# Prologue reordering around the first RMS norm, with a two-slot accumulator for the adaLN projections

A Trainium2 kernel in raw Bass, reviewed for correctness before it was run.

## The reference

~~~python
import math
import jax, jax.numpy as jnp
from jax import lax
import numpy as np
D_MODEL = 1024
BATCH = 1
SEQ = 256
DEPTH = 2
CHUNK = 64
Q_BLOCK = 128
A_HEADS = 8
A_HEAD_DIM = 64
IDX_HEADS = 4
IDX_DIM = 64
TOPK_MAX = 256
B_HEADS = 4
B_HEAD_DIM = 64
C_HEADS = 8
C_HEAD_DIM = 64
REL_BUCKETS = 32
REL_MAX_DIST = 128
D_FF = 2816
N_EXPERTS = 8
TOP_K_EXPERTS = 2
D_FF_EXPERT = 3584
EPS = 1e-6
SUBLN_EPS = 1e-5
A_WIDTH = A_HEADS * A_HEAD_DIM
B_WIDTH = B_HEADS * 2 * B_HEAD_DIM
C_WIDTH = C_HEADS * C_HEAD_DIM
BRANCH_WIDTHS = (A_WIDTH, B_WIDTH, C_WIDTH)
MIX_WIDTH = A_WIDTH + B_WIDTH + C_WIDTH
N_BRANCHES = 3
IN_SIZES = (A_WIDTH, A_WIDTH, A_WIDTH,
            IDX_HEADS * IDX_DIM, IDX_DIM, IDX_HEADS,
            B_WIDTH, B_WIDTH, B_WIDTH,
            C_WIDTH, C_WIDTH, C_WIDTH,
            N_BRANCHES * D_MODEL)
IN_WIDTH = sum(IN_SIZES)
N_DENSE = (DEPTH + 1) // 2
N_MOE = DEPTH // 2
kernel_name = "hybrid_dsa_diff_stickbreak_moe_block"
def rmsnorm(x, g, eps=EPS):
    x32 = x.astype(jnp.float32)
    y = x32 * lax.rsqrt(jnp.mean(x32 * x32, axis=-1, keepdims=True) + eps)
    return y.astype(x.dtype) * g
def rel_bucket(rel):
    half = REL_BUCKETS // 2
    max_exact = half // 2
    bucket = jnp.where(rel > 0, half, 0)
    n = jnp.abs(rel)
    nf = jnp.maximum(n, 1).astype(jnp.float32)
    large = max_exact + (jnp.log(nf / max_exact) / math.log(REL_MAX_DIST / max_exact)
                         * (half - max_exact)).astype(jnp.int32)
    large = jnp.minimum(large, half - 1)
    return bucket + jnp.where(n < max_exact, n, large)
def dsa_mixer(q, k, v, qi, ki, wi, bias_tab):
    bsz, s_len = q.shape[0], q.shape[1]
    topk = min(TOPK_MAX, s_len // 4)
    n_blk = s_len // CHUNK
    key_pos = jnp.arange(s_len)
    scale = A_HEAD_DIM ** -0.5
    def block(i):
        t0 = i * CHUNK
        qb = lax.dynamic_slice_in_dim(q, t0, CHUNK, axis=1)
        qib = lax.dynamic_slice_in_dim(qi, t0, CHUNK, axis=1)
        wib = lax.dynamic_slice_in_dim(wi, t0, CHUNK, axis=1)
        dots = jnp.einsum('bqhd,bsd->bqhs', qib, ki) * (IDX_DIM ** -0.5)
        score = jnp.einsum('bqh,bqhs->bqs', wib, jax.nn.relu(dots)).astype(jnp.float32)
        limit = t0 + CHUNK
        score = jnp.where((key_pos < limit)[None, None, :], score, -jnp.inf)
        _, sel = lax.top_k(score, topk)
        valid = sel < limit
        k_sel = jax.vmap(lambda kk, ii: kk[ii])(k, sel)
        v_sel = jax.vmap(lambda vv, ii: vv[ii])(v, sel)
        qpos = t0 + jnp.arange(CHUNK)
        bias = bias_tab[rel_bucket(sel - qpos[None, :, None])]
        logits = jnp.einsum('bqhd,bqkhd->bhqk', qb, k_sel).astype(jnp.float32) * scale
        logits = logits + jnp.transpose(bias, (0, 3, 1, 2)).astype(jnp.float32)
        logits = jnp.where(valid[:, None], logits, -jnp.inf)
        p = jax.nn.softmax(logits, axis=-1).astype(v.dtype)
        o = jnp.einsum('bhqk,bqkhd->bqhd', p, v_sel)
        return o.reshape(bsz, CHUNK, A_WIDTH)
    out = lax.map(block, jnp.arange(n_blk))
    return jnp.moveaxis(out, 0, 1).reshape(bsz, s_len, A_WIDTH)
def diff_mixer(q, k, v, lam, lam_init, subln_g, bias_tab):
    bsz, s_len = q.shape[0], q.shape[1]
    n_blk = s_len // Q_BLOCK
    key_pos = jnp.arange(s_len)
    scale = B_HEAD_DIM ** -0.5
    def block(i):
        t0 = i * Q_BLOCK
        qb = lax.dynamic_slice_in_dim(q, t0, Q_BLOCK, axis=1)
        qpos = t0 + jnp.arange(Q_BLOCK)
        logits = jnp.einsum('bqhmd,bshmd->bhmqs', qb, k).astype(jnp.float32) * scale
        bias = bias_tab[rel_bucket(key_pos[None, :] - qpos[:, None])]
        bias = jnp.transpose(bias, (2, 0, 1)).astype(jnp.float32)
        mask = (key_pos[None, :] // CHUNK) <= (qpos[:, None] // CHUNK)
        logits = jnp.where(mask, logits + bias[None, :, None], -jnp.inf)
        p = jax.nn.softmax(logits, axis=-1)
        attn = (p[:, :, 0] - lam * p[:, :, 1]).astype(v.dtype)
        o = jnp.einsum('bhqs,bshe->bqhe', attn, v)
        o = rmsnorm(o, subln_g, SUBLN_EPS) * (1.0 - lam_init)
        return o.reshape(bsz, Q_BLOCK, B_WIDTH)
    out = lax.map(block, jnp.arange(n_blk))
    return jnp.moveaxis(out, 0, 1).reshape(bsz, s_len, B_WIDTH)
def stickbreak_mixer(q, k, v):
    bsz, s_len = q.shape[0], q.shape[1]
    n_blk = s_len // Q_BLOCK
    key_pos = jnp.arange(s_len)
    scale = C_HEAD_DIM ** -0.5
    def block(i):
        t0 = i * Q_BLOCK
        qb = lax.dynamic_slice_in_dim(q, t0, Q_BLOCK, axis=1)
        qpos = t0 + jnp.arange(Q_BLOCK)
        z = jnp.einsum('bqhd,bshd->bhqs', qb, k).astype(jnp.float32) * scale
        strict = key_pos[None, :] < qpos[:, None]
        log_1mb = jnp.where(strict, jax.nn.log_sigmoid(-z), 0.0)
        between = lax.cumsum(log_1mb, axis=3, reverse=True) - log_1mb
        w = jnp.where(strict, jnp.exp(jax.nn.log_sigmoid(z) + between), 0.0)
        o = jnp.einsum('bhqs,bshd->bqhd', w.astype(v.dtype), v)
        return o.reshape(bsz, Q_BLOCK, C_WIDTH)
    out = lax.map(block, jnp.arange(n_blk))
    return jnp.moveaxis(out, 0, 1).reshape(bsz, s_len, C_WIDTH)
def swiglu(h, w1, w3, w2):
    return (jax.nn.silu(h @ w1) * (h @ w3)) @ w2
def moe_swiglu(h, w_r, b_r, w1, w3, w2):
    logits = (h @ w_r).astype(jnp.float32) + b_r
    top_val, top_idx = lax.top_k(logits, TOP_K_EXPERTS)
    top_w = jax.nn.softmax(top_val, axis=-1)
    combine = jnp.sum(jax.nn.one_hot(top_idx, N_EXPERTS, dtype=jnp.float32)
                      * top_w[..., None], axis=-2).astype(h.dtype)
    out = jnp.zeros_like(h)
    for e in range(N_EXPERTS):
        out = out + combine[..., e:e + 1] * swiglu(h, w1[e], w3[e], w2[e])
    return out
def setup_inputs(seed: int = 0) -> dict:
    key = jax.random.key(seed)
    ks = jax.random.split(key, 24)
    nrm = jax.random.normal
    f32 = jnp.float32
    w_br = jnp.concatenate(
        [nrm(ks[7 + j], (DEPTH, w, D_MODEL), f32) * w ** -0.5 for j, w in enumerate(BRANCH_WIDTHS)],
        axis=1)
    return {
        "x": nrm(ks[0], (BATCH, SEQ, D_MODEL), f32),
        "c": nrm(ks[1], (BATCH, D_MODEL), f32),
        "w_ada": nrm(ks[2], (DEPTH, D_MODEL, 6 * D_MODEL), f32) * 0.5 * D_MODEL ** -0.5,
        "b_ada": nrm(ks[3], (DEPTH, 6 * D_MODEL), f32) * 0.02,
        "norm1_g": 1.0 + 0.02 * nrm(ks[4], (DEPTH, D_MODEL), f32),
        "norm2_g": 1.0 + 0.02 * nrm(ks[5], (DEPTH, D_MODEL), f32),
        "w_in": nrm(ks[6], (DEPTH, D_MODEL, IN_WIDTH), f32) * D_MODEL ** -0.5,
        "w_br": w_br,
        "w_out": nrm(ks[10], (DEPTH, D_MODEL, D_MODEL), f32) * D_MODEL ** -0.5,
        "rel_bias": nrm(ks[11], (REL_BUCKETS, A_HEADS + B_HEADS), f32) * 0.5,
        "lam_params": nrm(ks[12], (DEPTH, 4, B_HEAD_DIM), f32) * 0.1,
        "subln_g": 1.0 + 0.02 * nrm(ks[13], (DEPTH, 2 * B_HEAD_DIM), f32),
        "ffn_w1": nrm(ks[14], (N_DENSE, D_MODEL, D_FF), f32) * D_MODEL ** -0.5,
        "ffn_w3": nrm(ks[15], (N_DENSE, D_MODEL, D_FF), f32) * D_MODEL ** -0.5,
        "ffn_w2": nrm(ks[16], (N_DENSE, D_FF, D_MODEL), f32) * D_FF ** -0.5,
        "router_w": nrm(ks[17], (N_MOE, D_MODEL, N_EXPERTS), f32) * D_MODEL ** -0.5,
        "router_b": nrm(ks[18], (N_MOE, N_EXPERTS), f32) * 0.01,
        "moe_w1": nrm(ks[19], (N_MOE, N_EXPERTS, D_MODEL, D_FF_EXPERT), f32) * D_MODEL ** -0.5,
        "moe_w3": nrm(ks[20], (N_MOE, N_EXPERTS, D_MODEL, D_FF_EXPERT), f32) * D_MODEL ** -0.5,
        "moe_w2": nrm(ks[21], (N_MOE, N_EXPERTS, D_FF_EXPERT, D_MODEL), f32) * D_FF_EXPERT ** -0.5,
        "final_g": 1.0 + 0.02 * nrm(ks[22], (D_MODEL,), f32),
    }
def reference(x, c, w_ada, b_ada, norm1_g, norm2_g, w_in, w_br, w_out, rel_bias,
              lam_params, subln_g, ffn_w1, ffn_w3, ffn_w2, router_w, router_b,
              moe_w1, moe_w3, moe_w2, final_g):
    bsz, s_len = x.shape[0], x.shape[1]
    in_offsets = [int(o) for o in np.cumsum(IN_SIZES)[:-1]]
    br_offsets = [int(o) for o in np.cumsum(BRANCH_WIDTHS)[:-1]]
    bias_a = rel_bias[:, :A_HEADS]
    bias_b = rel_bias[:, A_HEADS:]
    for l in range(DEPTH):
        mod = jax.nn.silu(c) @ w_ada[l] + b_ada[l]
        sh1, sc1, g1, sh2, sc2, g2 = jnp.split(mod[:, None, :], 6, axis=-1)
        h = rmsnorm(x, norm1_g[l]) * (1.0 + sc1) + sh1
        parts = jnp.split(h @ w_in[l], in_offsets, axis=-1)
        (qa, ka, va, qi, ki, wi, qb, kb, vb, qc, kc, vc, gl) = parts
        o_a = dsa_mixer(qa.reshape(bsz, s_len, A_HEADS, A_HEAD_DIM),
                        ka.reshape(bsz, s_len, A_HEADS, A_HEAD_DIM),
                        va.reshape(bsz, s_len, A_HEADS, A_HEAD_DIM),
                        qi.reshape(bsz, s_len, IDX_HEADS, IDX_DIM), ki,
                        wi * IDX_HEADS ** -0.5, bias_a)
        lam_init = 0.8 - 0.6 * math.exp(-0.3 * l)
        lp = lam_params[l].astype(jnp.float32)
        lam = jnp.exp(jnp.sum(lp[0] * lp[1])) - jnp.exp(jnp.sum(lp[2] * lp[3])) + lam_init
        o_b = diff_mixer(qb.reshape(bsz, s_len, B_HEADS, 2, B_HEAD_DIM),
                         kb.reshape(bsz, s_len, B_HEADS, 2, B_HEAD_DIM),
                         vb.reshape(bsz, s_len, B_HEADS, 2 * B_HEAD_DIM),
                         lam, lam_init, subln_g[l], bias_b)
        o_c = stickbreak_mixer(qc.reshape(bsz, s_len, C_HEADS, C_HEAD_DIM),
                               kc.reshape(bsz, s_len, C_HEADS, C_HEAD_DIM),
                               vc.reshape(bsz, s_len, C_HEADS, C_HEAD_DIM))
        gates = jax.nn.sigmoid(gl.reshape(bsz, s_len, N_BRANCHES, D_MODEL))
        w_rows = jnp.split(w_br[l], br_offsets, axis=0)
        merged = (gates[:, :, 0] * (o_a @ w_rows[0])
                  + gates[:, :, 1] * (o_b @ w_rows[1])
                  + gates[:, :, 2] * (o_c @ w_rows[2]))
        x = x + g1 * (merged @ w_out[l])
        h2 = rmsnorm(x, norm2_g[l]) * (1.0 + sc2) + sh2
        j = l // 2
        if l % 2 == 0:
            f = swiglu(h2, ffn_w1[j], ffn_w3[j], ffn_w2[j])
        else:
            f = moe_swiglu(h2, router_w[j], router_b[j], moe_w1[j], moe_w3[j], moe_w2[j])
        x = x + g2 * f
    return rmsnorm(x, final_g)
_drawn_inputs = setup_inputs
def setup_inputs(seed=0):
    import zlib
    import numpy as np
    out = dict(_drawn_inputs(seed))
    spreads = {}
    factors = {'norm1_g': 4.492,
     'norm2_g': 2.927,
     'lam_params': 3.734,
     'subln_g': 7.828,
     'router_b': 23.502,
     'final_g': 7.994}
    for name, (base, spread) in spreads.items():
        noise = np.random.default_rng([zlib.crc32(name.encode()), seed]).standard_normal(out[name].shape)
        drawn = base * np.exp(spread * noise) if base else spread * noise
        out[name] = __import__('jax').numpy.asarray(drawn.astype(out[name].dtype))
    for name, factor in factors.items():
        out[name] = (out[name] * factor).astype(out[name].dtype)
    return out
~~~

## The kernel before

This version passed the check below.

Parts that the change does not touch are left out, as marked.

~~~python
import math
from contextlib import ExitStack
import numpy as np
import concourse.bass as bass
from concourse import mybir
F32 = mybir.dt.float32
F32R = mybir.dt.float32r
I32 = mybir.dt.int32
U32 = mybir.dt.uint32
ACT = mybir.ActivationFunctionType
ALU = mybir.AluOpType
AX_X = mybir.AxisListType.X
P = 128
D = 1024
S = 256
NT = S // P
KD = D // P
L = 2
CHUNK = 64
TOPK = min(256, S // 4)
HEADS = 8
BHEADS = 4
HD = 64
IDX_HEADS = 4
SCALE = HD ** -0.5
BUCKETS, MAX_DIST = 32, 128
F_DENSE, F_MOE, EXPERTS = 2816, 3584, 8
FB = 256
NF_DENSE, NF_MOE = F_DENSE // FB, F_MOE // FB
MAX_JOBS = EXPERTS + (2 * S) // (P + 1)
EPS, SUB_EPS = 1e-6, 1e-5
NEG = -1.0e30
TAKEN = -3.0e38
HT = 2048
RAW, HI, LO = 6, 3, 2
JOB_LO = 3
IN_OFF = [0, 512, 1024, 1536, 1860, 2372, 2884, 3396, 3908, 4420] + [4932 + 512 * u for u in range(6)]
UNIT = P + S
REL = 384
# ... lines 40 to 49 left out
ADA = ([(0, n) for n in range(10)] + [(1, n) for n in (0, 1, 2, 3, 6, 7, 8, 9)]
       + [(0, 10), (0, 11), (1, 4), (1, 5), (1, 10), (1, 11)])
ADA_FIRST, ADA_STORED = 4, {0: 20, 1: 24}
def mixer_hts(l):
    hts = [("in", l, n, half) for n in range(10) for half in range(2)]
    for u in range(6):
        hts += [("in", l, 10 + u, 0), ("in", l, 10 + u, 1), ("br", l, u // 2, u % 2)]
    return hts + [("out", l, n, half) for n in range(2) for half in range(2)]
def ada_after(l, y):
    if 30 <= y < 34:
# ... lines 60 to 63 left out
def plan():
    g, s, at_g, at_s, order = 0, 0, {}, {}, []
    def put(key):
        nonlocal g, s
        at_g[key] = g
        g += 1
        if key[0] != "ada":
            at_s[key] = s
            s += 1
        order.append(key)
    base = {}
    for m in range(ADA_FIRST):
        for half in range(2):
            put(("ada", m, half))
    for l in range(L):
        for y, ht in enumerate(mixer_hts(l)):
            put(ht)
            for m, half in ada_after(l, y):
# ... lines 82 to 87 left out
AT_G, AT_S, FFN_BASE, ORDER = plan()
KEY_AT = {g: key for key, g in AT_G.items()}
JOB_SIXES = 3 * NF_MOE // 6
# ... lines 91 to 98 left out
def reuses(g, ring):
    return not isinstance(g[1], int) or count_of(g) >= ring
def blk(base, pairs=0):
    return (base, pairs)
def number(f):
    return f[0] + 2 * f[1]
# ... lines 105 to 114 left out
def bank_plan():
    ready, free, first = [], [], {}
    signals = 0
    def put(key, name, counts, last_ht=None):
        nonlocal signals
        first[key] = len(free)
        for i, n in enumerate(counts):
            free.append((name, n))
# ... lines 123 to 127 left out
    for l in range(L):
        put(("norm", l, 0), "h_ready", [8 * l + k + 1 for k in range(4)])
        for n in range(10):
            put(("in", l, n), "act_emptied", [32 * l + 2 * n + j + 1 for j in range(2)], ("in", l, n, 1))
# ... lines 132 to 135 left out
        for n in range(2):
            put(("out", l, n), "x_added", [8 * l + 2 * n + t + 1 for t in range(2)], ("out", l, n, 1))
        put(("norm", l, 1), "h_ready", [8 * l + 4 + k + 1 for k in range(4)])
    return ready, free, first
READY, FREE, FIRST_R = bank_plan()
UNITS = [("i", h) for h in range(4)] + [("a", h) for h in range(8)] + [("b", h) for h in range(8)] + [("c", h) for h in range(8)]
NU = len(UNITS)
SLOTS = ([(None, 1)] * 8
# ... lines 144 to 162 left out
def build(nc, x, c, w_ada, b_ada, norm1_g, norm2_g, w_in, w_br, w_out, rel_bias, lam_params, subln_g, ffn_w1,
          ffn_w3, ffn_w2, router_w, router_b, moe_w1, moe_w3, moe_w2, final_g, out, rel_rows, rel_skew):
    with ExitStack() as ctx:
        def sb(name, shape, dt=F32):
            return ctx.enter_context(nc.sbuf_tensor(name, shape, dt))
        def sem(name):
            return ctx.enter_context(nc.semaphore(name))
# ... lines 170 to 176 left out
        xs = sb("xs", [P, NT, D])
        xn = sb("xn", [P, NT, D])
        qk = sb("qk", [P, 2, 2, 4, S])
        vv = sb("vv", [P, 2, NT, 512])
        qi = sb("qi", [P, 2, S])
        ki = sb("ki", [P, S])
        wi = sb("wi", [P, NT, IDX_HEADS])
        bias = sb("bias", [P, HEADS + BHEADS, S])
        cmask = sb("cmask", [P, S])
        amask = sb("amask", [P, UNIT])
        gate = sb("gate", [P, NT, 512])
        gate_flat = gate[:, :, :].rearrange("p t n -> p (t n)")
        grow = sb("grow", [P, D])
        work = sb("work", [P, 6, UNIT])
        pt = sb("pt", [P, 2, UNIT])
        ada_acc = sb("ada_acc", [P, 512])
        ident = sb("ident", [P, P])
        ones = sb("ones", [P, P])
        before = sb("before", [P, P])
        ramp = sb("ramp", [P, P])
        vec_rows, c_rows = gate_flat[:, 384:512], gate_flat[0:KD, 512:640]
        rel_row = gate_flat[0:HEADS + BHEADS, 0:REL]
        vec_cols = sb("vec_cols", [P, P])
        sub = sb("sub", [P, L, 2 * HD])
        sub_flat = sub[:, :, :].rearrange("p l n -> p (l n)")
        ob = amask[:, 0:S].rearrange("p (t n) -> p t n", t=NT)
        wi_t = pt[:, 0, 0:S]
        tab = sb("tab", [HEADS + BHEADS, BUCKETS])
        small = sb("small", [P, 512])
        cut = [0]
        def vec(n):
# ... lines 208 to 250 left out
        ps = [ctx.enter_context(nc.psum_tensor(f"ps{i}", [P, 512], F32)) for i in range(8)]
        MISC, TP, OB = 3, 6, 7
# ... lines 253 to 279 left out
        ssq_ready = sem("ssq_ready")
        xn_ready = sem("xn_ready")
        h_ready, h_hi, h_lo = sem("h_ready"), sem("h_hi"), sem("h_lo")
        logits_ready = sem("logits_ready")
# ... lines 284 to 325 left out
        block = ctx.enter_context(nc.Block())
        def source(key):
            if key[0] == "ada":
                l, n = ADA[key[1]]
                return w_ada[l, key[2] * 512:key[2] * 512 + 512, n * 512:n * 512 + 512]
            kind, l, n, m = key
            if kind == "in":
                return w_in[l, m * 512:m * 512 + 512, IN_OFF[n]:IN_OFF[n] + 512]
# ... lines 334 to 337 left out
        def _(sp):
            def load(key):
                g = AT_G[key]
                slot = g % RAW
                before_it = KEY_AT[g - RAW] if g - RAW in KEY_AT else None
# ... lines 343 to 348 left out
                dst = raw[:, slot].rearrange("p (k n) -> p k n", k=4)
                src = source(key).rearrange("(k p) n -> p k n", p=P)
                for h in range(2):
                    sp.dma_start(dst[:, 2 * h:2 * h + 2], src[:, 2 * h:2 * h + 2]).then_inc(raw_in[slot], 16)
            def feed_forward(g0, s0, w1, w3, w2, nf, sixes=0):
# ... lines 354 to 356 left out
                def w13(n, f, half, more=0):
                    room(n, more)
                    slot = (g0 + n) % RAW
                    dst = raw[:, slot].rearrange("p (k w n) -> p k w n", k=4, w=2)
                    for w, wt in enumerate((w1, w3)):
                        src = wt[half * 512:half * 512 + 512, bass.ts(f, FB)].rearrange("(k p) n -> p k n", p=P)
                        sp.dma_start(dst[:, :, w], src).then_inc(raw_in[slot], 16)
                def w2_part(n, f, more=0):
# ... lines 365 to 390 left out
            for key in ORDER:
                if key[0] != "ffn":
                    load(key)
                else:
                    sp.wait_ge(ada_used, 2 * ADA_STORED[key[1]])
                    if key[1] == 0:
                        feed_forward(*FFN_BASE[0], ffn_w1[0], ffn_w3[0], ffn_w2[0], NF_DENSE)
# ... lines 398 to 408 left out
        def _(pool):
            pool.dma_start(tab[:, :], rel_bias.rearrange("b h -> h b"), allow_slow_non_contiguous=True).then_inc(tab_in, 16)
            pool.dma_start(qk_flat[:, 0:512], lam_params.rearrange("l v n -> (l v n)").partition_broadcast(P)).then_inc(lam_in, 16)
            pool.dma_start(sub_flat, subln_g.rearrange("l n -> (l n)").partition_broadcast(P)).then_inc(sub_in, 16)
            pool.dma_start(grow[:, :], b_ada[0, 2 * D:3 * D].partition_broadcast(P)).then_inc(grow_in, 16)
            pool.dma_start(rw[:, :, :], router_w[0].rearrange("(k p) e -> p k e", p=P)).then_inc(rw_in, 16)
            pool.dma_start(rb, router_b[0].partition_broadcast(P)).then_inc(rb_in, 16)
            pool.memset(ones[:, :], 1.0).then_inc(pool_step, 1)
            pool.memset(cmask[:, :], 0.0).then_inc(pool_step, 1)
            pool.memset(rel_row[:, REL - 1:REL], 0.0).then_inc(pool_step, 1)
            pool.wait_ge(pool_step, 3)
            pool.affine_select(out=ident[:, :], in_=ones[:, :], compare_op=ALU.is_equal, fill=0.0, base=0,
                               pattern=[[-1, P]], channel_multiplier=1).then_inc(consts, 1)
            pool.affine_select(out=before[:, :], in_=ones[:, :], compare_op=ALU.is_gt, fill=0.0, base=0,
                               pattern=[[1, P]], channel_multiplier=-1).then_inc(consts, 1)
            pool.iota(ramp[:, :], pattern=[[1, P]], base=0, channel_multiplier=0,
                      allow_small_or_imprecise_dtypes=True).then_inc(consts, 1)
            pool.wait_ge(tab_in, 16)
            runs = bucket_runs()
# ... lines 428 to 458 left out
        def _(act):
# ... lines 460 to 464 left out
            def split_hi(g, s):
# ... lines 466 to 468 left out
                act.activation(hi[:, slot_of(s, HI)], raw[:, slot_of(g, RAW)], ACT.Copy).then_inc(hi_ready, 1)
            def split(key):
                split_hi(nth(AT_G[key]), nth(AT_S[key]))
            def norm(n):
                for t in range(NT):
                    if n:
# ... lines 475 to 562 left out
            def feed_forward(T, g0, s0, nf, sixes=0, loops=0, between=(), done=None):
# ... lines 564 to 589 left out
                    step(blk(f))
                if between:
                    between[-1]()
                start = max(2, len(between))
                pairs = (nf - start) // 2
                with act.Fori(0, pairs) as i:
                    step(blk(start, i))
                    step(blk(start + 1, i))
                for n in range(start + 2 * pairs, nf):
                    step(blk(n))
                copy_hi(blk(nf - 1))
            act.wait_ge(vec_done, 1)
            act.activation(c_col, c_col, ACT.Silu).then_inc(c_silu, 1)
            act.wait_ge(lam_sums, 4)
            act.activation(lam_e, lam_e, ACT.Exp).then_inc(lam_exp, 1)
            for l in range(L):
                hts = mixer_hts(l)
                norm(2 * l)
                h_split(2 * l)
                if l == 0:
                    split(hts[0])
                y = 0
                for i, (_, n) in enumerate(SLOTS):
                    unit, back1, back2, back3, back4 = units_at(i)
                    if n:
                        split(hts[y + 1])
                    if back2 is not None:
                        copy_pt(l, back2)
                    if unit is not None:
                        softmax(l, unit)
                    elif back1 is not None:
                        stick_exp(l, back1)
                    for k in range(n):
                        if k:
                            split(hts[y + 1])
                        if hts[y][0] == "in" and hts[y][3] == 1:
                            empty(l, hts[y][2])
                        y += 1
                    if back4 is not None and UNITS[back4][0] == "b":
# ... lines 629 to 638 left out
                for y in range(38, 41):
                    split(hts[y + 1])
                for k in range(2):
                    split_hi(nth(FFN_BASE[l][0] + k), nth(FFN_BASE[l][1] + k))
                norm(2 * l + 1)
                if l == 0:
                    h_split(1)
                    feed_forward(NT, *FFN_BASE[0], NF_DENSE)
                    split(mixer_hts(1)[0])
            for t in range(NT):
                act.wait_ge(router_d, t + 1)
# ... lines 650 to 656 left out
            def copy_spread(job):
                act.wait_ge(spread_ps, job + 1)
                act.activation(spread, ps[MISC][:, 0:2 * P].rearrange("p (t n) -> p t n", t=NT),
                               ACT.Copy).then_inc(spread_ready, 1)
            def do_job(job, done=None):
# ... lines 662 to 675 left out
            copy_y(last_job)
            norm(4)
        @block.vector
        def _(dve):
# ... lines 680 to 684 left out
            def split_lo(g, s, ring=LO):
# ... lines 686 to 688 left out
                dve.tensor_tensor(lo_slot(slot_of(s, ring)), raw[:, slot_of(g, RAW)], hi[:, slot_of(s, HI)].bitcast(F32),
                                  ALU.subtract).then_inc(lo_ready, 1)
            def split(key):
                split_lo(nth(AT_G[key]), nth(AT_S[key]))
            stored = [0]
            def ada_store(m):
                stored[0] = m + 1
                l, n = ADA[m]
                dve.wait_ge(ada_ps, m + 1)
                if n in (4, 5, 10, 11):
                    dve.wait_ge(g2_in if n > 5 else grow_in, 16 * (l + 1))
                    dst = (g2_row if n > 5 else grow)[:, 512 * (n % 2):512 * (n % 2) + 512]
                    dve.tensor_tensor(dst, ps[MISC][:, :], dst, ALU.add).then_inc(ada_done, 1)
                else:
                    v = {0: 0, 1: 1, 3: 2, 4: 3}[n // 2]
                    dve.tensor_tensor(mods[:, l, v, 4 * (n % 2):4 * (n % 2) + 4], ps[MISC][:, 0:4],
                                      vec_cols[:, 64 * l + 4 * n:64 * l + 4 * n + 4], ALU.add).then_inc(ada_done, 1)
            def ada(m, half):
                g = AT_G[("ada", m, half)]
                if half == 0 and stored[0] < m:
                    ada_store(m - 1)
                dve.wait_ge(raw_in[g % RAW], 32 * (g // RAW + 1))
                wt = raw[:, g % RAW].rearrange("p (k n) -> p k n", k=4)
                for k in range(4):
                    col = c_col[:, 4 * half + k:4 * half + k + 1]
                    if half == 0 and k == 0:
                        ins = dve.tensor_scalar(ada_acc[:, :], wt[:, k], col, None, ALU.mult)
                    else:
                        ins = dve.scalar_tensor_tensor(ada_acc[:, :], wt[:, k], col, ada_acc[:, :], ALU.mult, ALU.add)
                    if k < 3:
                        link(ins)
                ins.then_inc(ada_used, 1)
                dve.wait_ge(ada_used, 2 * m + half + 1)
            def rsqrt(y, v, t):
                link(dve.tensor_scalar(t.bitcast(I32), v.bitcast(I32), 1, None, ALU.logical_shift_right))
                link(dve.tensor_scalar(y.bitcast(I32), t.bitcast(I32), -1.0, float(0x5F3759DF), ALU.mult, ALU.add))
                for _ in range(3):
                    link(dve.tensor_tensor(t, y, y, ALU.mult))
                    link(dve.scalar_tensor_tensor(t, t, -0.5, v, ALU.mult, ALU.mult))
                    link(dve.scalar_tensor_tensor(y, t, 1.5, y, ALU.add, ALU.mult))
            def norm(n, l=0, which=0):
                if n == 1:
                    split_lo(nth(FFN_BASE[0][0] + 1), nth(FFN_BASE[0][1] + 1))
                elif n == 3:
                    dve.wait_ge(split_used, FFN_BASE[1][1])
                    split_lo(nth(FFN_BASE[1][0]), nth(FFN_BASE[1][1]), JOB_LO)
                dve.wait_ge(ssq_ready, 2 * n + 2)
                link(dve.tensor_scalar(msq, ssq, 1.0 / D, EPS, ALU.mult, ALU.add))
                rsqrt(rs, msq, rt)
                if n == 2 * L:
                    return
                for t in range(NT):
                    dve.tensor_scalar(xn[:, t], xs[:, t], rs[:, t:t + 1], None, ALU.mult).then_inc(xn_ready, 1)
                col = 64 * l + 48 + 8 * which
                link(dve.scalar_tensor_tensor(mul_col, mods[:, l, 2 * which + 1], 1.0, vec_cols[:, col:col + 8],
                                              ALU.add, ALU.mult))
            def h_make(l, which):
                n = 2 * l + which
                split_it = (l, which) != (1, 1)
                tmp = h_tmp if split_it else h_router
                def low(kp):
                    dve.wait_ge(h_hi, 4 * n + kp + 1)
                    dve.tensor_tensor(act_lo[:, 2 * kp:2 * kp + 2], h_tmp[:, kp % 2].rearrange("p (k n) -> p k n", k=2),
                                      act_hi[:, 2 * kp:2 * kp + 2].bitcast(F32), ALU.subtract).then_inc(h_lo, 1)
                for kp in range(4):
                    r = FIRST_R[("norm", l, which)] + kp
                    written(dve, r)
                    if split_it and kp >= 2:
                        dve.wait_ge(h_lo, 4 * n + kp - 1)
                    for j in range(2):
                        k = 2 * kp + j
                        ins = dve.tensor_scalar(tmp[:, kp % (2 if split_it else 4), j * S:j * S + S], ps[r % 3][:, j * S:j * S + S],
                                                mul_col[:, k:k + 1], mods[:, l, 2 * which, k:k + 1], ALU.mult, ALU.add)
                    ins.then_inc(h_ready, 1)
                    if split_it and kp:
# ... lines 764 to 902 left out
            def feed_forward(T, g0, s0, nf, sixes=0, loops=0, between=(), ahead=0):
# ... lines 904 to 931 left out
                start = max(2, len(between))
                pairs = (nf - start) // 2
                with dve.Fori(0, pairs) as i:
                    step(blk(start, i))
                    step(blk(start + 1, i))
                for n in range(start + 2 * pairs, nf):
                    step(blk(n))
                copy_lo(blk(nf - 1))
            def route():
                tiles = range(NT)
                def both(make):
                    make(0)
                    link(make(1))
                both(lambda t: dve.tensor_tensor(logit[t], ps[MISC][:, 8 * t:8 * t + 8], rb, ALU.add))
                both(lambda t: dve.max(top8[t], logit[t]))
                both(lambda t: dve.max_index(idx_u[:, 8 * t:8 * t + 8], top8[t], logit[t]))
# ... lines 948 to 960 left out
                dve.wait_ge(pos_ps, 1)
                both(lambda t: dve.scalar_tensor_tensor(pos2[:, t], ps[MISC][:, 16 + 8 * t:24 + 8 * t], 1.0, sel2[:, t],
                                                        ALU.add, ALU.mult))
                both(lambda t: dve.tensor_scalar(pos2[:, t], pos2[:, t], -1.0, None, ALU.add))
                dve.tensor_scalar(over, ps[MISC][:, 32:40], float(P), None, ALU.is_gt)
                for t in tiles:
                    dve.tensor_copy(job_pos[:, 0:EXPERTS, t], pos2[:, t])
# ... lines 968 to 980 left out
                        link(dve.tensor_tensor(junk8, over_sel, src, ALU.mult))
                        link(dve.reduce_sum(dst, junk8, AX_X))
                link(dve.tensor_scalar(job_pos[:, EXPERTS:MAX_JOBS, :], job_pos[:, EXPERTS:MAX_JOBS, :], -float(P), None, ALU.add))
                link(dve.tensor_scalar(job_exp_f[:, MAX_JOBS:MAX_JOBS + 1], over_no[:, EXPERTS - 1:EXPERTS], float(EXPERTS - 1),
                                       None, ALU.add))
                dve.tensor_copy(job_i[0:1, :], job_exp_f[0:1, 0:MAX_JOBS + 1]).then_inc(jobs_ready, 1)
                dve.wait_ge(jobs_ready, 1)
            dve.wait_ge(vec_t, 1)
            dve.tensor_copy(vec_cols[:, :], ps[MISC][:, 0:P])
            dve.tensor_copy(c_col, ps[MISC][:, P:P + KD]).then_inc(vec_done, 1)
            dve.wait_ge(lam_in, 16)
            for l in range(L):
                for i in range(2):
                    link(dve.tensor_tensor(lam_rows[:, l, 2 * i], lam_rows[:, l, 2 * i], lam_rows[:, l, 2 * i + 1], ALU.mult))
                    dve.reduce_sum(lam_e[:, 2 * l + i:2 * l + i + 1], lam_rows[:, l, 2 * i], AX_X).then_inc(lam_sums, 1)
            dve.wait_ge(c_silu, 1)
            for m in range(ADA_FIRST):
                for half in range(2):
                    ada(m, half)
            ada_store(ADA_FIRST - 1)
            dve.wait_ge(lam_exp, 1)
            dve.wait_ge(sub_in, 16)
            for l in range(L):
                init = 0.8 - 0.6 * math.exp(-0.3 * l)
                link(dve.tensor_tensor(neg_lam[:, l:l + 1], lam_e[:, 2 * l + 1:2 * l + 2], lam_e[:, 2 * l:2 * l + 1], ALU.subtract))
                link(dve.tensor_scalar(neg_lam[:, l:l + 1], neg_lam[:, l:l + 1], -init, None, ALU.add))
                link(dve.tensor_scalar(sub[:, l], sub[:, l], 1.0 - init, None, ALU.mult))
            for l in range(L):
                hts = mixer_hts(l)
                dve.wait_ge(ada_done, (ADA_FIRST, 20)[l])
                norm(2 * l, l, 0)
                h_make(l, 0)
                if l == 0:
                    split(hts[0])
                    dve.wait_ge(bias_in, 16)
                    dve.memset(bias[0:64, :, S - CHUNK:S], NEG).then_inc(bias_ready, 1)
                    dve.wait_ge(bias_ready, 1)
                    dve.wait_ge(consts, 4)
                y, tile = 0, 0
                for i, (u, n) in enumerate(SLOTS):
                    unit, back1, back2, back3, back4 = units_at(i)
                    if u == "t":
                        topk(l, tile)
                        tile += 1
                    if unit is not None and UNITS[unit][0] == "i":
                        index_unit(l, unit)
                    elif unit is not None:
                        softmax_first(l, unit)
                    if back1 is not None and UNITS[back1][0] != "i":
                        softmax_second(l, back1)
                    for k in range(n):
                        split(hts[y + 1])
                        for m, half in ada_after(l, y):
                            ada(m, half)
                        if hts[y][0] == "br":
                            merge(l, 2 * hts[y][2] + hts[y][3])
                        y += 1
                    if back4 is not None and UNITS[back4][0] == "b":
# ... lines 1039 to 1045 left out
                    dve.wait_ge(m_hi, 4 * l + kp + 1)
                    dve.tensor_tensor(act_lo[:, 2 * kp:2 * kp + 2], ps[r % 3][:, :].rearrange("p (k n) -> p k n", k=2),
                                      act_hi[:, 2 * kp:2 * kp + 2].bitcast(F32), ALU.subtract).then_inc(m_lo, 1)
                ada_store(ADA_STORED[l] - 1)
                dve.wait_ge(ada_done, ADA_STORED[l])
                for y in range(38, 42):
                    if y < 41:
                        split(hts[y + 1])
                    elif l == 0:
                        split_lo(nth(FFN_BASE[0][0]), nth(FFN_BASE[0][1]))
                    if hts[y][3] == 1:
                        for t in range(NT):
                            r = FIRST_R[("out", l, hts[y][2])] + t
                            written(dve, r)
                            residual(ps[r % 3][:, :], t, hts[y][2], grow)
                norm(2 * l + 1, l, 1)
                h_make(l, 1)
                if l == 1:
                    split_lo(nth(FFN_BASE[1][0] + 1), nth(FFN_BASE[1][1] + 1), JOB_LO)
                    dve.wait_ge(router_ps, 4)
                    dve.wait_ge(rb_in, 16)
                    route()
                if l == 0:
                    feed_forward(NT, *FFN_BASE[0], NF_DENSE, ahead=2)
                    split(mixer_hts(1)[0])
                    dve.wait_ge(split_used, FFN_BASE[0][1] + 3 * NF_DENSE)
                    for t in range(NT):
                        for n in range(2):
                            residual(ps[4 + 2 * t + n][:, :], t, n, g2_row)
            dve.memset(moe_acc, 0.0).then_inc(acc_done, 1)
            def one_hots(job):
# ... lines 1077 to 1110 left out
            for t in range(NT):
                for n in range(2):
                    residual(moe_acc[:, t, 512 * n:512 * n + 512], t, n, g2_row)
            norm(4)
            dve.wait_ge(fg_in, 16)
            for t in range(NT):
# ... lines 1117 to 1119 left out
        def _(pe):
            def three(dst, st_hi, st_lo, mv_hi, mv_lo, first, last):
                pe.matmul(dst, st_hi, mv_hi, start=first, stop=False, skip_group_check=True)
                pe.matmul(dst, st_hi, mv_lo, start=False, stop=False, skip_group_check=True)
                return pe.matmul(dst, st_lo, mv_hi, start=False, stop=last, skip_group_check=True)
            def weights(s, ring=LO):
                pe.wait_ge(hi_ready, count_of(s) + 1)
                pe.wait_ge(lo_ready, count_of(s) + 1)
                return hi[:, slot_of(s, HI)], lo_slot(slot_of(s, ring))
            def bank_free(r):
                if r >= 3:
                    pe.wait_ge(signal[FREE[r - 3][0]], FREE[r - 3][1])
            def ada_sum(m):
                l, n = ADA[m]
                pe.wait_ge(ada_used, 2 * m + 2)
                if m:
                    pe.wait_ge(ada_done, m)
                if n in (4, 5, 10, 11):
                    ins = pe.matmul(ps[MISC][:, :], ones[:, :], ada_acc[:, :], start=True, stop=True)
                else:
                    for j in range(4):
                        ins = pe.matmul(ps[MISC][:, j:j + 1], ada_acc[:, P * j:P * j + P], ones[:, 0:1], start=True, stop=True)
                ins.then_inc(ada_ps, 1)
            def transpose_x(key, n=None):
                for kp in range(4):
                    r = FIRST_R[key] + kp
                    bank_free(r)
                    for j in range(2):
                        for t in range(NT):
                            k = 2 * kp + j
                            ins = pe.transpose(ps[r % 3][:, j * S + t * P:j * S + t * P + P], xn[:, t, k * P:k * P + P],
                                               ident[:, :])
                    ins.then_inc(proj_ready, 1)
                    if n == 3 and kp:
                        router(kp - 1)
                if n == 3:
                    router(3)
            def router(kp):
                pe.wait_ge(h_ready, 12 + kp + 1)
                for j in range(2):
                    k = 2 * kp + j
                    for t in range(NT):
                        ins = pe.matmul(ps[MISC][:, 8 * t:8 * t + 8], h_router[:, kp, j * S + t * P:j * S + t * P + P],
                                        rw[:, k], start=(k == 0 and t == 0), stop=(k == KD - 1), skip_group_check=True)
                ins.then_inc(router_ps, 1)
            def mixer_ht(l, key):
                s = AT_S[key]
                w_hi, w_lo = (w.rearrange("p (k n) -> p k n", k=4) for w in weights(nth(s)))
                kind, _, n, m = key
                first_r = FIRST_R[("br", l, 2 * n + m) if kind == "br" else (kind, l, n)]
                opens, closes = kind == "br" or m == 0, kind == "br" or m == 1
# ... lines 1171 to 1198 left out
            def logits(l, u):
# ... lines 1200 to 1209 left out
                for t in range(NT):
                    if kind == "i":
                        q, k = qi[base:base + HD, ch, t * P:t * P + P], ki[base:base + HD, 0:P * (t + 1)]
                    else:
                        st = 1 if kind == "b" else 0
                        q, k = qk[base:base + HD, st, 0, ch, t * P:t * P + P], qk[base:base + HD, st, 1, ch, 0:P * (t + 1)]
                    ins = pe.matmul(ps[4 + u % 2][:, P * t:P * t + P * (t + 1)], q, k, start=True, stop=True)
                ins.then_inc(logits_ready, 1)
            def transpose_p(l, u):
# ... lines 1219 to 1264 left out
            def feed_forward(T, s0, nf, sixes=0, loops=0, between=()):
# ... lines 1266 to 1312 left out
                    between[-1]()
                start = max(2, len(between))
                pairs = (nf - start) // 2
                with pe.Fori(0, pairs) as i:
                    step(blk(start, i))
                    step(blk(start + 1, i))
                for n in range(start + 2 * pairs, nf):
                    step(blk(n))
                transpose_f(blk(nf - 1))
                w2_part(3 * nf - 1, blk(nf - 1), last=True)
            pe.wait_ge(consts, 1)
            pe.wait_ge(vec_in, 16 * 3 * L)
            pe.wait_ge(c_in, 16)
            pe.transpose(ps[MISC][:, 0:P], vec_rows, ident[:, :])
            pe.transpose(ps[MISC][:, P:P + KD], c_rows, ident[0:KD, 0:KD]).then_inc(vec_t, 1)
            for m in range(ADA_FIRST):
                if m == 0:
                    pe.wait_ge(vec_done, 1)
                ada_sum(m)
            for l in range(L):
                hts = mixer_hts(l)
                pe.wait_ge(xn_ready, 4 * l + 2)
                transpose_x(("norm", l, 0))
                pe.wait_ge(h_hi, 8 * l + 4 if l == 0 else 12)
                pe.wait_ge(h_lo, 8 * l + 4 if l == 0 else 12)
                y = 0
                for i, (_, n) in enumerate(SLOTS):
                    unit, back1, back2, back3, back4 = units_at(i)
                    if unit is not None and UNITS[unit] == ("i", 0):
                        pe.wait_ge(act_emptied, 32 * l + 8)
                        for t in range(NT):
                            ins = pe.transpose(ps[TP][:, HD * t:HD * t + HD], wi_t[64:128, t * P:t * P + P], ident[64:128, 64:128])
                        ins.then_inc(wi_t_ready, 1)
                    if unit is not None:
                        if UNITS[unit][1] == 0 and UNITS[unit][0] != "i":
                            pe.wait_ge(act_emptied, 32 * l + {"a": 8, "b": 14, "c": 20}[UNITS[unit][0]])
                        logits(l, unit)
                    if back2 is not None:
                        transpose_p(l, back2)
                    for k in range(n):
                        if y:
                            for m, half in ada_after(l, y - 1):
                                if half:
                                    ada_sum(m)
                        if hts[y][0] == "br":
                            pe.wait_ge(o_hi_ready, 12 * l + 4 * hts[y][2] + 4)
                            pe.wait_ge(o_lo_ready, 12 * l + 4 * hts[y][2] + 4)
                        mixer_ht(l, hts[y])
                        y += 1
                    if back4 is not None:
# ... lines 1363 to 1376 left out
                for y in range(38, 42):
                    mixer_ht(l, hts[y])
                pe.wait_ge(xn_ready, 4 * l + 4)
                if l == 1:
                    pe.wait_ge(rw_in, 16)
                transpose_x(("norm", l, 1), 2 * l + 1)
                if l == 0:
                    pe.wait_ge(h_hi, 8)
                    pe.wait_ge(h_lo, 8)
                    feed_forward(NT, FFN_BASE[0][1], NF_DENSE)
            pe.wait_ge(sel_ready, 2)
            for col, terms in ((16, [(before, 0)]), (24, [(ones, 0), (before, 1)]), (32, [(ones, 0), (ones, 1)])):
                for i, (mat, t) in enumerate(terms):
                    ins = pe.matmul(ps[MISC][:, col:col + 8], mat[:, :], sel2[:, t], start=(i == 0), stop=(i == len(terms) - 1),
                                    skip_group_check=True)
            ins.then_inc(pos_ps, 1)
            def gather(job, b, two_before=None):
# ... lines 1394 to 1401 left out
            def transpose_hot(job):
                for t in range(NT):
                    ins = pe.transpose(ps[MISC][:, t * P:t * P + P], one_hot_w[:, t], ident[:, :])
                ins.then_inc(spread_ps, 1)
            def scatter(job, t, n):
# ... lines 1407 to 1409 left out
                else:
                    pe.wait_ge(acc_done, 4 * job + (n + 2))
                pe.matmul(ps[6 + n][:, :], spread[:, t], y_sb[:, 512 * n:512 * n + 512], start=True,
                          stop=True).then_inc(scat_ps, 1)
            def do_job(job, done=None):
                pe.wait_ge(gath_hi, 2 * job + 2)
                pe.wait_ge(gath_lo, 2 * job + 2)
                def scatters(*pairs):
                    if done is not None:
                        for t, n in pairs:
                            scatter(done, t, n)
                def last_scatter():
# ... lines 1422 to 1436 left out
_INS = ["x", "c", "w_ada", "b_ada", "norm1_g", "norm2_g", "w_in", "w_br", "w_out", "rel_bias", "lam_params", "subln_g",
        "ffn_w1", "ffn_w3", "ffn_w2", "router_w", "router_b", "moe_w1", "moe_w3", "moe_w2", "final_g"]
def kernel(**inputs):
# ... lines 1440 to 1445 left out
    for name in _INS:
        a = _np.ascontiguousarray(inputs[name])
        arrays[f"in_{name}_dram"] = a
        args.append(nc.dram_tensor(f"in_{name}_dram", a.shape, _mybir.dt.from_np(a.dtype), kind="ExternalInput").ap())
    args.append(nc.dram_tensor("out_0_dram", (1, S, D), _mybir.dt.float32, kind="ExternalOutput").ap())
    heads = HEADS + BHEADS
    args.append(nc.dram_tensor("rel_rows", (heads, REL), _mybir.dt.float32, kind="Internal").ap())
    args.append(nc.dram_tensor("rel_skew", (P, heads * REL + 1), _mybir.dt.float32, kind="Internal").ap())
# ... lines 1454 to 1457 left out
~~~

## The change

The change fills idle time at the start of the kernel. The first norm of x and three of its four pairs of PE transposes run before the adaLN matrix-vector products, because they need only x and not the modulation. The adaLN accumulator gets two slots, so the Vector engine can start the first half of product m while the PE still sums product m-1, and the store of m-1 moves to the second half of m. The first weight half-tile is split earlier on both engines, and the modulation-dependent multiplier moves out of `norm` into `make_mul`.

~~~diff
--- before.py
+++ after.py
@@ -188,9 +188,9 @@
         gate_flat = gate[:, :, :].rearrange("p t n -> p (t n)")
         grow = sb("grow", [P, D])
         work = sb("work", [P, 6, UNIT])
         pt = sb("pt", [P, 2, UNIT])
-        ada_acc = sb("ada_acc", [P, 512])
+        ada_acc = sb("ada_acc", [P, 2, 512])
         ident = sb("ident", [P, P])
         ones = sb("ones", [P, P])
         before = sb("before", [P, P])
         ramp = sb("ramp", [P, P])
@@ -601,14 +601,16 @@
             act.wait_ge(vec_done, 1)
             act.activation(c_col, c_col, ACT.Silu).then_inc(c_silu, 1)
             act.wait_ge(lam_sums, 4)
             act.activation(lam_e, lam_e, ACT.Exp).then_inc(lam_exp, 1)
+            norm(0)
             for l in range(L):
                 hts = mixer_hts(l)
-                norm(2 * l)
+                if l:
+                    norm(2 * l)
+                else:
+                    split(hts[0])
                 h_split(2 * l)
-                if l == 0:
-                    split(hts[0])
                 y = 0
                 for i, (_, n) in enumerate(SLOTS):
                     unit, back1, back2, back3, back4 = units_at(i)
                     if n:
@@ -704,18 +706,19 @@
                     dve.tensor_tensor(mods[:, l, v, 4 * (n % 2):4 * (n % 2) + 4], ps[MISC][:, 0:4],
                                       vec_cols[:, 64 * l + 4 * n:64 * l + 4 * n + 4], ALU.add).then_inc(ada_done, 1)
             def ada(m, half):
                 g = AT_G[("ada", m, half)]
-                if half == 0 and stored[0] < m:
+                if half == 1 and stored[0] < m:
                     ada_store(m - 1)
+                acc = ada_acc[:, m % 2]
                 dve.wait_ge(raw_in[g % RAW], 32 * (g // RAW + 1))
                 wt = raw[:, g % RAW].rearrange("p (k n) -> p k n", k=4)
                 for k in range(4):
                     col = c_col[:, 4 * half + k:4 * half + k + 1]
                     if half == 0 and k == 0:
-                        ins = dve.tensor_scalar(ada_acc[:, :], wt[:, k], col, None, ALU.mult)
+                        ins = dve.tensor_scalar(acc, wt[:, k], col, None, ALU.mult)
                     else:
-                        ins = dve.scalar_tensor_tensor(ada_acc[:, :], wt[:, k], col, ada_acc[:, :], ALU.mult, ALU.add)
+                        ins = dve.scalar_tensor_tensor(acc, wt[:, k], col, acc, ALU.mult, ALU.add)
                     if k < 3:
                         link(ins)
                 ins.then_inc(ada_used, 1)
                 dve.wait_ge(ada_used, 2 * m + half + 1)
@@ -725,9 +728,9 @@
                 for _ in range(3):
                     link(dve.tensor_tensor(t, y, y, ALU.mult))
                     link(dve.scalar_tensor_tensor(t, t, -0.5, v, ALU.mult, ALU.mult))
                     link(dve.scalar_tensor_tensor(y, t, 1.5, y, ALU.add, ALU.mult))
-            def norm(n, l=0, which=0):
+            def norm(n):
                 if n == 1:
                     split_lo(nth(FFN_BASE[0][0] + 1), nth(FFN_BASE[0][1] + 1))
                 elif n == 3:
                     dve.wait_ge(split_used, FFN_BASE[1][1])
@@ -738,8 +741,9 @@
                 if n == 2 * L:
                     return
                 for t in range(NT):
                     dve.tensor_scalar(xn[:, t], xs[:, t], rs[:, t:t + 1], None, ALU.mult).then_inc(xn_ready, 1)
+            def make_mul(l, which):
                 col = 64 * l + 48 + 8 * which
                 link(dve.scalar_tensor_tensor(mul_col, mods[:, l, 2 * which + 1], 1.0, vec_cols[:, col:col + 8],
                                               ALU.add, ALU.mult))
             def h_make(l, which):
@@ -992,12 +996,14 @@
             for l in range(L):
                 for i in range(2):
                     link(dve.tensor_tensor(lam_rows[:, l, 2 * i], lam_rows[:, l, 2 * i], lam_rows[:, l, 2 * i + 1], ALU.mult))
                     dve.reduce_sum(lam_e[:, 2 * l + i:2 * l + i + 1], lam_rows[:, l, 2 * i], AX_X).then_inc(lam_sums, 1)
+            norm(0)
             dve.wait_ge(c_silu, 1)
             for m in range(ADA_FIRST):
                 for half in range(2):
                     ada(m, half)
+            split(mixer_hts(0)[0])
             ada_store(ADA_FIRST - 1)
             dve.wait_ge(lam_exp, 1)
             dve.wait_ge(sub_in, 16)
             for l in range(L):
@@ -1007,12 +1013,13 @@
                 link(dve.tensor_scalar(sub[:, l], sub[:, l], 1.0 - init, None, ALU.mult))
             for l in range(L):
                 hts = mixer_hts(l)
                 dve.wait_ge(ada_done, (ADA_FIRST, 20)[l])
-                norm(2 * l, l, 0)
+                if l:
+                    norm(2 * l)
+                make_mul(l, 0)
                 h_make(l, 0)
                 if l == 0:
-                    split(hts[0])
                     dve.wait_ge(bias_in, 16)
                     dve.memset(bias[0:64, :, S - CHUNK:S], NEG).then_inc(bias_ready, 1)
                     dve.wait_ge(bias_ready, 1)
                     dve.wait_ge(consts, 4)
@@ -1057,9 +1064,10 @@
                         for t in range(NT):
                             r = FIRST_R[("out", l, hts[y][2])] + t
                             written(dve, r)
                             residual(ps[r % 3][:, :], t, hts[y][2], grow)
-                norm(2 * l + 1, l, 1)
+                norm(2 * l + 1)
+                make_mul(l, 1)
                 h_make(l, 1)
                 if l == 1:
                     split_lo(nth(FFN_BASE[1][0] + 1), nth(FFN_BASE[1][1] + 1), JOB_LO)
                     dve.wait_ge(router_ps, 4)
@@ -1134,15 +1142,15 @@
                 pe.wait_ge(ada_used, 2 * m + 2)
                 if m:
                     pe.wait_ge(ada_done, m)
                 if n in (4, 5, 10, 11):
-                    ins = pe.matmul(ps[MISC][:, :], ones[:, :], ada_acc[:, :], start=True, stop=True)
+                    ins = pe.matmul(ps[MISC][:, :], ones[:, :], ada_acc[:, m % 2], start=True, stop=True)
                 else:
                     for j in range(4):
-                        ins = pe.matmul(ps[MISC][:, j:j + 1], ada_acc[:, P * j:P * j + P], ones[:, 0:1], start=True, stop=True)
+                        ins = pe.matmul(ps[MISC][:, j:j + 1], ada_acc[:, m % 2, P * j:P * j + P], ones[:, 0:1], start=True, stop=True)
                 ins.then_inc(ada_ps, 1)
-            def transpose_x(key, n=None):
-                for kp in range(4):
+            def transpose_x(key, n=None, pairs=range(4)):
+                for kp in pairs:
                     r = FIRST_R[key] + kp
                     bank_free(r)
                     for j in range(2):
                         for t in range(NT):
@@ -1324,16 +1332,18 @@
             pe.wait_ge(vec_in, 16 * 3 * L)
             pe.wait_ge(c_in, 16)
             pe.transpose(ps[MISC][:, 0:P], vec_rows, ident[:, :])
             pe.transpose(ps[MISC][:, P:P + KD], c_rows, ident[0:KD, 0:KD]).then_inc(vec_t, 1)
+            pe.wait_ge(xn_ready, 2)
+            transpose_x(("norm", 0, 0), pairs=range(3))
             for m in range(ADA_FIRST):
                 if m == 0:
                     pe.wait_ge(vec_done, 1)
                 ada_sum(m)
             for l in range(L):
                 hts = mixer_hts(l)
                 pe.wait_ge(xn_ready, 4 * l + 2)
-                transpose_x(("norm", l, 0))
+                transpose_x(("norm", l, 0), pairs=range(4) if l else [3])
                 pe.wait_ge(h_hi, 8 * l + 4 if l == 0 else 12)
                 pe.wait_ge(h_lo, 8 * l + 4 if l == 0 else 12)
                 y = 0
                 for i, (_, n) in enumerate(SLOTS):
~~~

## The check

The check is the build for the chip, then a run in the instruction-level simulator with its race detector on. The run must end, and the outputs must be finite and agree with the reference within bounds. The ways it can end:

A. it passes
B. a data race: two accesses to the same memory (SBUF, PSUM or DRAM) that nothing orders, a PSUM bank conflict among them
C. a semaphore race: a wait that different increments can meet, or an increment or clear that is not ordered with a wait and can change what the wait sees
D. deadlock or hang: instructions wait on each other for ever, whether the build finds the cycle, the simulator stops, or the run times out
E. NaN or inf turns up in an output or on the way
F. wrong values: finite, but they differ from the reference by more than the check allows
G. a read of memory that was never written or still holds another tile's data, or an access out of bounds
H. the build refuses the kernel: no space, an operand or instruction that the hardware rules do not allow, or a check of the builder such as low-precision accumulation
I. the chip stops the program with an error

## The review, before the run

**Accumulator slots.** DVE writes `ada_acc[:, m % 2]` and PE reads it in `ada_sum(m)` after `pe.wait_ge(ada_used, 2 * m + 2)`. Before DVE overwrites a slot for m, `ada_sum(m-2)` must have finished.
- `ada(m-1, 1)` runs `ada_store(m-2)` when it is not yet stored, and that waits `ada_ps >= m-1`, so the slot is free.
- Prologue: `ada(1,1)` stores 0, `ada(2,1)` stores 1, `ada(3,1)` stores 2, and the explicit call stores 3. With `stored[0]` = 4, `ada(4,1)` skips.
- At the end of layer 0, 19 is stored explicitly, and `ada(20,1)` skips.

No product is stored twice or missed.

**MISC bank.** `ada_sum(m)` overwrites `ps[MISC]` only after `ada_done >= m`. That increment comes from `ada_store(m-1)` inside `ada(m,1)`, ahead of the increment to `ada_used` 2m+2 that PE also needs. The later store therefore adds no wait on PE. The first sum still waits for `vec_done`.

**Cycles in the prologue.**
- ACT finishes `c_silu` and the lam exponentials, then `norm(0)`. Its place in the ACT stream is unchanged.
- DVE supplies `vec_done` and four `lam_sums` before its own `norm(0)`, which waits `ssq_ready >= 2`.
- PE issues `vec_t` before waiting `xn_ready >= 2`. DVE reaches that count without any `ada_ps`.

No loop closes here.

**Early transposes.** `FIRST_R[("norm", 0, 0)]` is 0, so pairs 0 to 2 use ring banks 0 to 2 and `bank_free` waits for nothing. Pair 3 has r = 3 and needs `h_ready >= 1`, which DVE gives only after `ada_store(3)`. It is correctly left behind the four `ada_sum` calls; hoisting it too would have deadlocked. `proj_ready` still rises in the same order. Layer 1 and the router norm keep all four pairs.

**First weight tile.** Its key has g = 8, raw slot 2, so `raw_in[2]` must reach 64. SP loads it once g = 2 is consumed, at `ada_used` 3.
- ACT splits it before `h_split(0)` and needs nothing from `h_make`.
- DVE splits it after all eight `ada` halves and before `ada_store(3)`. It needs only ACT's `hi_ready` 1.
- hi and lo slots 0 are in first use, and both counts keep their order.

**Mixer trips.** `ada(m,1)` now blocks on `ada_ps` m, where `ada(m,0)` blocked before. The wait sits later in the DVE stream, so PE has had more time and no new cycle arises. Both layers still flush with `ada_store(ADA_STORED[l] - 1)` and wait `ada_done` before the output residuals.

**Norm split.** `make_mul(0, 0)` follows `dve.wait_ge(ada_done, 4)`, so `mods` for shift and scale are stored. It stays linked before `h_make` reads `mul_col`. `norm(4)` still returns early, and norms 1 and 3 keep their weight splits.

**Values and unwritten reads.** The arithmetic is unchanged. `xn` is written for both tiles before PE reads it, and each hoisted pair fills all 512 columns of its bank. Each slot's first write is the `tensor_scalar`, so NaN fill cannot enter.

**Shapes.** `ada_acc[:, m % 2]` is [128, 512]. The stationary slice `ada_acc[:, m % 2, P * j:P * j + P]` is [128, 128].

**Least trusted place.** SBUF space: `ada_acc` grows by 2 KiB per partition. The visible tensors, with `raw`, `hi`, `lo`, `act_hi` and `act_lo` inferred from their use, come to about 191 KiB after the growth. The Trainium skill's SBUF page gives about 208 KiB usable. Some allocations are not shown, and aliases such as `ob` in `amask` hint at a tight budget. A hidden 2-D alias of `ada_acc` would also break, though none is visible. These two points are not closed by shown code, but roughly 17 KiB remains for the unseen tensors.

Chances: A 82%, B 4%, C 1%, D 4%, E 1%, F 2%, G 1%, H 5%, I 0%.

Forecast: A

## The result

The version passed the check.

## Which parts matter

Each of these was run through the same check:

- the change without its part at lines 192 to 610 (from `ada_acc = sb("ada_acc", [P, 512])`) of the kernel before: was refused by the build ("AssertionError: tensor_scalar free size mismatch: AP[0] has 1 elements per partition, AP[1] has 512 elements per partition /   line 1462, in kernel: build(nc, *args) /   line 678, in build: @block.vector")
- the change without its part at lines 708 to 717 (from `if half == 0 and stored[0] < m:`) of the kernel before: was refused by the build ("AssertionError: tensor_scalar free size mismatch: AP[0] has 1024 elements per partition, AP[1] has 512 elements per partition /   line 1463, in kernel: build(nc, *args) /   line 680, in build: @block.vector")
- the change without its part at lines 1138 to 1335 (from `ins = pe.matmul(ps[MISC][:, :], ones[:, :], ada_acc[:, :], start=True,`) of the kernel before: was refused by the build ("IndexError: slice (Some(0), Some(128), None) for dimension 1 is out of range [0, 2] for [128, 2, 512] /   line 1462, in kernel: build(nc, *args) /   line 1127, in build: @block.tensor")

## Why

**Accumulator slots.** `ada(m, 0)` writes `ada_acc[:, m % 2]`, whose last reader is `ada_sum(m-2)`. Before that write, DVE has run `ada_store(m-2)`, normally in `ada(m-1, 1)`, and it waits on `dve.wait_ge(ada_ps, m + 1)`, which for index m-2 means a count of m-1. That count shows that PE has finished reading the slot.

Explicit stores keep the chain whole. `ada_store(ADA_FIRST - 1)` stores index 3 and `ada_store(ADA_STORED[l] - 1)` stores 19 and 23, so `stored[0] < m` skips what is already done. Moving the store to `half == 1` with one slot would have let DVE overwrite columns PE might still be reading (not run).

**Bank MISC.** `ada_sum(m)` waits for `ada_used` 2m+2 and then `pe.wait_ge(ada_done, m)`. In `ada(m, 1)` the store of m-1 stands ahead of the increment to 2m+2, so PE gains no new wait and cannot overwrite an unread sum.

**Early transposes.** `FIRST_R[("norm", 0, 0)]` is 0, so `pairs=range(3)` fills banks 0, 1 and 2, and `bank_free` waits for nothing while `r < 3`. MISC is bank 3.

Pair 3 has r = 3 and waits for `h_ready` 1. In DVE code order, `ada_store(0)` inside `ada(1, 1)` comes first and `h_make(0, 0)`, which raises `h_ready`, comes after it. With all four pairs hoisted, PE would wait for `h_ready` ahead of `ada_sum(0)`, while DVE waited for `ada_ps` 1 ahead of `h_make`. That is a deadlock (not run).

**Hoisted norm.** ACT waits `lam_sums` 4 and then runs `norm(0)`. DVE gives its four `lam_sums` and then enters its own `norm(0)`, which waits `ssq_ready` 2. With DVE's `norm(0)` above the lam loop, each would have waited for the other (not run; that ACT's `norm` raises `ssq_ready` is inferred, as most of its body is left out). PE issues `vec_t` before `pe.wait_ge(xn_ready, 2)`, so DVE can start.

**First weight split.** On DVE, `split(mixer_hts(0)[0])` now precedes `h_make(0, 0)`. It reads `hi`, which ACT's `split(hts[0])` writes, and ACT's split now precedes `h_split(0)`. Had ACT kept the old order, its split would stand behind `h_split(0)`, which by its name needs DVE's `h_make`, while DVE's split stood ahead of `h_make`. That would be a cycle (not run; the waits of `split_lo` and the body of `h_split` are left out).

**Multiplier.** `make_mul(0, 0)` follows `dve.wait_ge(ada_done, (ADA_FIRST, 20)[l])`. The first four entries of `ADA` fill shift and scale of layer 0. Left inside the hoisted `norm(0)`, the multiply would have read `mods` before their write (not run).

**What the runs decide.** The full change passes. All three partial versions were refused by the build on shapes: 1 against 512 elements per partition, 1024 against 512, and an `IndexError` on `[128, 2, 512]`. They show that the allocation, the DVE accumulation and the PE reads must change together.

They do not test the moved store, the ACT order or the hoisted transposes, because each stopped at the build first. What is said here of those orderings rests on reading the code. No timing is shown, so whether idle time shrank is open.

## On a chip

The pass does not show a run on the chip or the time saved. The Trainium skill's PSUM page says that two engines in one bank and quadrant at once raise an error there; by the code, the hoisted transposes use banks 0 to 2 while the adaLN sums use bank 3, and semaphores order reuse, but no chip run confirms it.

## The review in hindsight

The forecast was right. The deciding step was to follow each moved wait against the other engines in code order. It found that r = 3 needs `h_ready >= 1`, that this comes only after `ada_store(3)`, and that "hoisting it too would have deadlocked". It also tied slot reuse to the store of m-2 with counts through the explicit flushes at 3 and 19.

One argument is loosely put: "The wait sits later in the DVE stream, so PE has had more time" speaks of time, which orders nothing. The sound reason has two parts: what DVE ran ahead of the wait still runs ahead of it, and, as the MISC paragraph says, PE already needed `ada_used` 2m+2, and the store precedes that increment.

Its least trusted place, SBUF space and a possible hidden view of `ada_acc`, could not be closed from the printed lines. The pass shows that the build accepted the larger tensor. The 5% on H was a fair price for that.

## What to carry to other kernels

When a buffer gains a second slot, check three things together: the allocation, every writer's index and every reader's index; the runs here were refused when any one lagged. Then find the wait that proves the reader of two rounds ago is done, and count it through explicit flushes as well as the loop. When work is hoisted across engines, list each wait it carries along and check that its signal does not stand behind something the hoisting engine still owes. A partial run that dies on a shape says nothing about ordering.
